# A change to a kernel

A Trainium2 kernel in Tile. Each change is traced through the code before it is run; then its result is given, and at the end why.

## The inputs

From the reference program:

~~~python
D_MODEL = 1024
BATCH = 1
SEQ = 512
DEPTH = 1
HEAD_DIM = 128
HEADS_PER_GROUP = 4
DILATED_GROUPS = ((128, 1), (512, 4), (2048, 16))
N_GROUPS = 3
N_ATTN_HEADS = N_GROUPS * HEADS_PER_GROUP
ATTN_QKV_WIDTH = N_ATTN_HEADS * HEAD_DIM
ATTN_OUT_WIDTH = HEADS_PER_GROUP * HEAD_DIM
BAND_BLOCK = 128
LRU_WIDTH = D_MODEL
LRU_HEADS = 4
LRU_HEAD_DIM = LRU_WIDTH // LRU_HEADS
CONV_WIDTH = 4
LRU_C = 8.0
D_FF = 2816
REL_BUCKETS = 32
REL_MAX_DISTANCE = 2048
NORM_EPS = 1e-6
N_BRANCHES = 2
W_IN_COLS = 3 * ATTN_QKV_WIDTH + 2 * LRU_WIDTH + N_BRANCHES * D_MODEL
kernel_name = "hybrid_dilated_attn_rglru_macaron"
_drawn_inputs = setup_inputs
def setup_inputs(seed: int = 0) -> dict:
    key = jax.random.key(seed)
    ks = jax.random.split(key, 32)
    f32 = jnp.float32
    def w(k, shape, fan_in):
        return jax.random.normal(k, shape, f32) * (fan_in ** -0.5)
    def gain(k):
        return 1.0 + 0.05 * jax.random.normal(k, (DEPTH, D_MODEL), f32)
    a0 = jax.random.uniform(ks[20], (DEPTH, LRU_WIDTH), f32, 0.9, 0.999)
    s = a0 ** (1.0 / LRU_C)
    a_param = jnp.log(s) - jnp.log1p(-s)
    return {
        "x": jax.random.normal(ks[0], (BATCH, SEQ, D_MODEL), f32),
        "ffn1_norm_pre": gain(ks[1]),
        "ffn1_norm_post": gain(ks[2]),
        "ffn1_w_gate": w(ks[3], (DEPTH, D_MODEL, D_FF), D_MODEL),
        "ffn1_w_up": w(ks[4], (DEPTH, D_MODEL, D_FF), D_MODEL),
        "ffn1_w_down": w(ks[5], (DEPTH, D_FF, D_MODEL), D_FF),
        "mix_norm_pre": gain(ks[6]),
        "mix_norm_post": gain(ks[7]),
        "w_in": w(ks[8], (DEPTH, D_MODEL, W_IN_COLS), D_MODEL),
        "rel_bias_table": 0.2 * jax.random.normal(ks[9], (REL_BUCKETS, N_ATTN_HEADS), f32),
        "conv_w": w(ks[10], (DEPTH, CONV_WIDTH, LRU_WIDTH), CONV_WIDTH),
        "conv_b": 0.02 * jax.random.normal(ks[11], (DEPTH, LRU_WIDTH), f32),
        "lru_w_x": w(ks[12], (DEPTH, LRU_HEADS, LRU_HEAD_DIM, LRU_HEAD_DIM), LRU_HEAD_DIM),
        "lru_b_x": 0.02 * jax.random.normal(ks[13], (DEPTH, LRU_HEADS, LRU_HEAD_DIM), f32),
        "lru_w_a": w(ks[14], (DEPTH, LRU_HEADS, LRU_HEAD_DIM, LRU_HEAD_DIM), LRU_HEAD_DIM),
        "lru_b_a": 0.02 * jax.random.normal(ks[15], (DEPTH, LRU_HEADS, LRU_HEAD_DIM), f32),
        "lru_a_param": a_param,
        "w_attn_branch": w(ks[16], (DEPTH, ATTN_OUT_WIDTH, D_MODEL), ATTN_OUT_WIDTH),
        "w_rec_branch": w(ks[17], (DEPTH, LRU_WIDTH, D_MODEL), LRU_WIDTH),
        "w_out": w(ks[18], (DEPTH, D_MODEL, D_MODEL), D_MODEL),
        "ffn2_norm_pre": gain(ks[21]),
        "ffn2_norm_post": gain(ks[22]),
        "ffn2_w_gate": w(ks[23], (DEPTH, D_MODEL, D_FF), D_MODEL),
        "ffn2_w_up": w(ks[24], (DEPTH, D_MODEL, D_FF), D_MODEL),
        "ffn2_w_down": w(ks[25], (DEPTH, D_FF, D_MODEL), D_FF),
    }
def setup_inputs(seed=0):
    import zlib
    import numpy as np
    out = dict(_drawn_inputs(seed))
    spreads = {}
    factors = {'lru_b_x': 8.0, 'lru_b_a': 8.0, 'ffn2_norm_post': 3.566}
    for name, (base, spread) in spreads.items():
        noise = np.random.default_rng([zlib.crc32(name.encode()), seed]).standard_normal(out[name].shape)
        drawn = base * np.exp(spread * noise) if base else spread * noise
        out[name] = __import__('jax').numpy.asarray(drawn.astype(out[name].dtype))
    for name, factor in factors.items():
        out[name] = (out[name] * factor).astype(out[name].dtype)
    return out
~~~

## The kernel

This version passes the check below. Parts that the changes do not touch are left out, as marked.

~~~python
import math
from contextlib import ExitStack
import numpy as np
import concourse.bass as bass
import concourse.tile as tile
from concourse import mybir
from concourse._compat import with_exitstack
F32 = mybir.dt.float32
F32R = mybir.dt.float32r
AF = mybir.ActivationFunctionType
ALU = mybir.AluOpType
AX = mybir.AxisListType
P = 128
T = 512
D = 1024
KC = D // P
NF = 22
FF_PARTS = ((0, 4), (4, 8), (8, 12), (12, 16), (16, 22))
# ... lines 19 to 23 left out
HB = 256
# ... lines 25 to 27 left out
AHEAD = 100
EVAC = 200
NFIRST = 5
WARM = 10
VALUES = (0, 1, 2)
QKB = 6
CB = 6
GATE1 = ((), (0, 1), (2, 3, 4), (5, 6, 7))
# ... lines 36 to 41 stand in the diff
    order = [("std", f) for f in range(NSTD[n])]
    after = {FF_PARTS[a + 1][0] + i: (a, i) for a in SEVEN[n] for i in range(len(SEVEN_STEPS))}
    if 0 not in SEVEN[n]:
        order += [("down", 0, 0), ("down", 0, 1)]
    ready = False
    for f in range(NSTD[n], NF):
        if not ready:
            order.append(("prep", f))
        if f in after:
            order.append(("prepd",) + after[f])
        ready = f + 1 < NF
        if ready:
            order.append(("prep", f + 1))
        if f in after:
            order.append(("seeds",) + after[f])
        order.append(("prod", f))
        if f in after:
            order.append(("down7",) + after[f])
# ... lines 60 to 65 stand in the diff
        for kk in range(part_blocks(a)):
            plan.append((("down", n, a, half, kk), 1024))
    def ffn(n):
        for ev in ffn_order(n):
            if ev[0] == "std":
                plan.append((("gate", n, ev[1]), 1024))
                plan.append((("up", n, ev[1]), 1024))
            elif ev[0] == "prep":
                plan.append((("gu", n, ev[1]), 2048))
            elif ev[0] == "down":
                down(n, *ev[1:])
            elif ev[0] == "prepd":
                for q in SEVEN_RAW[ev[2]]:
                    plan.append((("dq", n, ev[1], q), 1024))
        for half in range(2):
            down(n, len(FF_PARTS) - 1, half)
    def values(g):
        for k in range(4):
            plan.append((("v", g, k), 1024))
    def qk(h):
        for g in range(NG):
            plan.append((("pair", g * 4 + h, 12 + g * 4 + h), 2048))
    ffn(1)
    del plan[:4]
    for k in range(KC):
        plan.insert(k, (("start", k), 512))
    for g in VALUES:
        values(g)
    for h in range(NH):
        qk(h)
    for c in range(0, KC, 2):
        plan.append((("pair", 52 + c, 53 + c), 2048))
    for m in range(KC):
        plan.append((("attn", m), 512))
# ... lines 100 to 110 stand in the diff
        for kk in range(4):
            plan.append((("out", half, kk), 1024))
    ffn(2)
    return plan
def stream_groups():
    groups, cur, w = [], [], 0
    for key, width in stream_plan():
        if w + width > RAW_W or (cur and cur[0][0][0] == "start"):
            groups.append(cur)
            cur, w = [], 0
        cur.append((key, w, width))
        w += width
    groups.append(cur)
# ... lines 124 to 132 left out
def hybrid_layer(ctx: ExitStack, tc: tile.TileContext, xT: bass.AP, xN: bass.AP, wst: bass.AP,
                 first: bass.AP, rows: bass.AP, consts: bass.AP, bias: bass.AP, out: bass.AP):
    nc = tc.nc
    DVE, ACT, PE = nc.vector, nc.scalar, nc.tensor
    cpool = ctx.enter_context(tc.tile_pool(name="cpool", bufs=1))
    bpool = ctx.enter_context(tc.tile_pool(name="bpool", bufs=6))
    wpool = ctx.enter_context(tc.tile_pool(name="wpool", bufs=4))
    tpool = ctx.enter_context(tc.tile_pool(name="tpool", bufs=4))
    npool = ctx.enter_context(tc.tile_pool(name="npool", bufs=1))
    psum = ctx.enter_context(tc.tile_pool(name="psum", bufs=1, space=bass.MemoryType.PSUM))
    dpool = ctx.enter_context(tc.tile_pool(name="dpool", bufs=1, space=bass.MemoryType.DRAM))
# ... lines 144 to 148 left out
    facc = cpool.tile([P, KC, T], F32, name="facc")
    hs = {}
    def new_h():
        hs["t"] = [bpool.tile([P, 4, T], F32, name="h", tag="b") for _ in range(2)]
    def hm(m, sl=slice(0, T)):
        return hs["t"][m // 4][:, m % 4, sl]
    def hb(b, sl=slice(0, D)):
        return hs["t"][b // 2].rearrange("p k t -> p (k t)")[:, b % 2 * D:b % 2 * D + D][:, sl]
# ... lines 157 to 162 left out
    same = cst[:, P:2 * P]
# ... lines 164 to 167 left out
    state = {"g": 0, "i": 0, "off": 0, "raw": None, "ahead": AHEAD}
    def raw_of(key):
        g, i = state["g"], state["i"]
        grp = groups[g]
        if i == 0:
            w = grp[-1][1] + grp[-1][2]
            raw = wpool.tile([P, RAW_W], F32, name="raw", tag="raw", bufs=2)
            src = bass.AP(tensor=wst.tensor, offset=wst.offset + state["off"], ap=[[w, P], [1, w]])
# ... lines 176 to 180 left out
        src = state["raw"][:, o:o + w]
# ... lines 182 to 186 left out
    def fetch(key, slot=None, ahead=0):
        with tc.high_priority(offset=ahead if slot else state["ahead"]):
            src = raw_of(key)
            w = src.shape[-1]
            t = slot() if slot else w8() if w > 512 else w4()
            split(t[:, 0, :w], t[:, 1, :w], src)
            return t[:, 0, :w], t[:, 1, :w]
    def w8():
        return wpool.tile([P, 2, 1024], F32R, name="w8", tag="w8", bufs=4)
    def w4():
        return wpool.tile([P, 2, 512], F32R, name="w4", tag="w4", bufs=2)
    def big(shape, dt=F32R):
        return bpool.tile(shape, dt, name="big", tag="b")
    def fetch_start():
        raws = [wpool.tile([P, RAW_W], F32, name="raw", tag="raw", bufs=2) for _ in range(2)]
# ... lines 202 to 222 left out
    def acc_ps():
        return psum.tile([P, T], F32, name="acc", tag="acc", bufs=5)
    def aux_ps():
        return psum.tile([P, T], F32, name="aux", tag="aux", bufs=3)
# ... lines 227 to 229 left out
        PE.matmul(ps, wh, xh, start=first, stop=False)
        PE.matmul(ps, wh, xl, start=False, stop=False)
        PE.matmul(ps, wl, xh, start=False, stop=last)
    class Act:
        def __init__(self, hi, lo):
            self.hi, self.lo, self.n = hi, lo, len(hi)
# ... lines 236 to 238 left out
    def gemm(ps, wt, x, sl=slice(0, T), ks=None):
        n = x.n
        a, b = k128(wt[0], n), k128(wt[1], n)
        for k in ks or range(n):
            mm3(ps, a[:, k, :], b[:, k, :], x.hi[k][:, sl], x.lo[k][:, sl], k == 0, k == n - 1)
# ... lines 244 to 256 left out
    HALVES = (slice(0, HB), slice(HB, T))
# ... lines 258 to 270 left out
        DVE.scalar_tensor_tensor(v, tot, more, y, op0=ALU.add, op1=ALU.mult)
# ... lines 272 to 291 left out
        with tc.high_priority(offset=EVAC):
# ... lines 293 to 300 left out
        ACT.activation(q, src, AF.Square, accum_out=t)
        return t
    def tokens(ps, ws, x, b, fill=lambda: None, ks=None):
# ... lines 304 to 322 left out
    def last_product(key, nk, x, added, grow, slots, block, fills={}, apart=False):
        sums = {}
        warm(eps)
        for half, fs in enumerate(FHALVES):
# ... lines 327 to 330 left out
            for b in range(4):
# ... lines 332 to 336 left out
                src, y = ps, fb(b, fs)
                if added:
                    DVE.tensor_add(y, ps, y)
                    src = y
# ... lines 341 to 345 left out
    class Boundary:
# ... lines 347 to 349 left out
        def block(self, b, sums):
# ... lines 351 to 353 left out
            r = root([square(hb(b, fs)) for fs in FHALVES], 1.0)
            us = []
            for fs in FHALVES:
                u = tmp("u")
                DVE.scalar_tensor_tensor(u, hb(b, fs), r, self.grow[:, fs], op0=ALU.mult, op1=ALU.mult)
                us.append(u)
            self.u[b] = us
        def turn(self, b):
            for i, u in enumerate(self.u.pop(b)):
# ... lines 363 to 365 left out
                src = ps.rearrange("p (k t) -> p k t", k=4)
                hi, lo = (t[:, :, b * P:(b + 1) * P] for t in (self.his[i], self.los[i]))
                ACT.activation(hi, src, AF.Copy)
                DVE.tensor_sub(lo, src, hi.bitcast(F32))
                ACT.activation(fb(b, FHALVES[i]), ps, AF.Copy)
    def act_of(his, los):
        return Act([his[k // 4][:, k % 4, :] for k in range(8)], [los[k // 4][:, k % 4, :] for k in range(8)])
    def x_forms(gname, r, pool):
        spool[0] = pool
# ... lines 375 to 377 left out
        def form(name, src, tile_=None):
            v = tile_ if tile_ is not None else big([P, 2, 4, HB])
            t[name] = v[:, 0], v[:, 1]
            split(v[:, 0], v[:, 1], src)
# ... lines 382 to 384 left out
        def sum2():
            d[2] = pool.tile([P, 4, HB], F32, name="t2", tag="s", bufs=2)
            DVE.scalar_tensor_tensor(d[2], x11, -1.0, d[1], op0=ALU.mult, op1=ALU.subtract)
        def scaled():
            for m in range(KC):
                DVE.scalar_tensor_tensor(hm(m), hm(m), col(gname, m), r, op0=ALU.mult, op1=ALU.mult)
# ... lines 391 to 399 left out
        def third():
            form("p6", d[2], tx_slot(pool))
            DVE.scalar_tensor_tensor(d[2], d[2], -1.0, x10, op0=ALU.mult, op1=ALU.subtract)
            form("p3", x11)
        def fourth():
            form("p4", d[2])
# ... lines 406 to 419 stand in the diff
            t[name] = tuple(z[i][:, :, HALVES[j]] for z in (his, los))
        def copies():
            for name in ("p1", "p2", "p3"):
                v = big([P, 2, 4, HB])
                for i in range(2):
                    nc.gpsimd.dma_start(v[:, i], t[name][i])
                t[name] = v[:, 0], v[:, 1]
        def form(name, v, src):
            t[name] = tuple(v[:, i].rearrange("p b (k t) -> p k b t", k=4) for i in range(2))
            split(v[:, 0], v[:, 1], src)
        def early():
            if copied:
                copies()
            d[1], d[2] = (pool.tile([P, 2, T], F32, name="ts", tag="s", bufs=2) for _ in range(2))
            DVE.tensor_sub(d[1], quarter(0, 0), x01)
            DVE.scalar_tensor_tensor(d[2], x11, -1.0, d[1], op0=ALU.mult, op1=ALU.subtract)
            DVE.tensor_sub(x01, x11, x01)
        def middle():
            form("p6", slot(), d[2])
            DVE.scalar_tensor_tensor(d[2], d[2], -1.0, x10, op0=ALU.mult, op1=ALU.subtract)
            form("p5", big([P, 2, 2, T]), d[1])
        def late():
            form("p7", big([P, 2, 2, T]), x01)
# ... lines 443 to 453 stand in the diff
            a, b, c, d = w8(), w8(), w8(), w4()
            split(a[:, 0, :], a[:, 1, :], raw[:, 1024:2048])
            DVE.tensor_add(g1, s12[:, 0, :], g1)
            split(b[:, 0, :], b[:, 1, :], s12.rearrange("p s c -> p (s c)"))
            split(c[:, 0, :], c[:, 1, :], raw[:, 0:1024])
            split(d[:, 0, :], d[:, 1, :], g1)
            lo, hi = slice(0, 512), slice(512, 1024)
            return {"p1": a[:, :, lo], "p2": a[:, :, hi], "p6": b[:, :, lo], "p5": b[:, :, hi],
                    "p7": c[:, :, lo], "p4": c[:, :, hi], "p3": d}
    def seventh(t, w, p, ps, start):
        if len(t[p][0].shape) == 4:
            ps = ps.rearrange("q (b t) -> q b t", b=2)
        for k in range(4):
            ks = slice(k * P, (k + 1) * P)
            wh, wl, xh, xl = w[p][:, 0, ks], w[p][:, 1, ks], t[p][0][:, k], t[p][1][:, k]
# ... lines 469 to 486 stand in the diff
        c5 = copy(z)
# ... lines 488 to 502 stand in the diff
            seventh(t, w, p, ps, start)
        def copy(ps):
            c = tpool.tile([P, HB], F32, name="c", tag="c", bufs=CB)
            with tc.high_priority(offset=EVAC):
                ACT.activation(c, ps, AF.Copy)
            return c
        def sum_of(dst, ps, c):
            with tc.high_priority(offset=EVAC):
                DVE.tensor_add(dst, seen(ps), seen(c))
# ... lines 512 to 514 left out
        sum_of(g[0], y, c1)
        product("p6", b, False)
        c6 = copy(b)
        product("p5", z, True)
        c5 = copy(z)
        product("p7", b, False)
        c7 = copy(b)
        sum_of(u[1], c7, c5)
        product("p4", y, True)
        sum_of(u[0], y, c7)
        product("p3", z, False)
        sum_of(g[1], z, c6)
    def ffn(n, x, r, forms_x, apool, pss):
        t, steps = forms_x
        acts, sevens = {}, {}
        def f32r_big():
            return apool.tile([P, 4, T], F32R, name="xf", tag="xf", bufs=4)
        def part_of(f):
            return next(a for a, (f0, f1) in enumerate(FF_PARTS) if f < f1)
        def act_at(f):
            a = part_of(f)
            i = f - FF_PARTS[a][0]
            if a == 0:
                if i == 0:
                    acts[0] = apool.tile([P, 8, T], F32R, name="act", tag="e", bufs=1)
                at = acts[0]
            else:
                if i == 0:
                    acts[a] = apool.tile([P, 4, T], F32R, name="act4", tag="tt", bufs=1)
                elif i % 2 == 0:
# ... lines 545 to 548 left out
        def part(a):
            his, los = zip(*(acts["at", f] for f in range(*FF_PARTS[a])))
            return Act(his, los)
        def into(f, put):
            a = part_of(f)
            if a not in SEVEN[n]:
                u = tmp("u")
                put(u, lambda ap: ap)
                split(*act_at(f), u)
                return
            i = f - FF_PARTS[a][0]
            if i == 0:
                sevens[a] = {"tt": apool.tile([P, 4, 2, HB], F32, name="tt", tag="tt", bufs=1)}
            x = sevens[a]
            tt = x["tt"]
            put(tt[:, i // 2 * 2:i // 2 * 2 + 2, i % 2, :], lambda ap: ap.rearrange("p (q t) -> p q t", q=2))
            q = tt.rearrange("p q j t -> p q (j t)")
            def pair(*ps):
                v = f32r_big().rearrange("p (s c) t -> p s (c t)", s=2)
                for k, p in enumerate(ps):
                    x[p] = v[:, :, k * T:k * T + T]
                return v
            def form(v, src):
                split(v[:, 0], v[:, 1], src)
            if i == (1 if a else 3):
                pair("p1", "p7")
                form(x["p1"], q[:, 0])
                DVE.tensor_sub(q[:, 0], q[:, 0], q[:, 1])
            if i == 3:
                with tc.high_priority(offset=AHEAD):
                    DVE.tensor_sub(q[:, 1], q[:, 3], q[:, 1])
                    form(x["p7"], q[:, 1])
                    two = pair("p6", "p4")
                    v = f32r_big().rearrange("p c t -> p (c t)")
                    x["p5"] = v[:, 0:2 * T].rearrange("p (s t) -> p s t", s=2)
                    form(x["p5"], q[:, 0])
                    DVE.scalar_tensor_tensor(q[:, 0], q[:, 3], -1.0, q[:, 0], op0=ALU.mult, op1=ALU.subtract)
                    DVE.scalar_tensor_tensor(q[:, 1], q[:, 0], -1.0, q[:, 2], op0=ALU.mult, op1=ALU.subtract)
                    form(two, tt[:, 0:2].rearrange("p q j t -> p (q j t)"))
                    form(pair("p2", "p3"), tt[:, 2:4].rearrange("p q j t -> p (q j t)"))
        def std_out(psg, psu, f):
            g = tmp("g")
            if r is None:
                ACT.activation(g, psg, AF.Silu)
                into(f, lambda dst, v: DVE.tensor_mul(dst, v(psu), v(g)))
                return
            u = tmp("u0")
            DVE.tensor_mul(g, psg, r)
            ACT.activation(g, g, AF.Silu)
            DVE.tensor_mul(u, psu, r)
            into(f, lambda dst, v: DVE.tensor_mul(dst, v(u), v(g)))
        def down(a, half):
            ws = [fetch(("down", n, a, half, kk)) for kk in range(part_blocks(a))]
            late = [aux_ps() for _ in range(3)] if half == 0 else []
            if late:
                tokens_late(late, ws, part(a))
            for b in range(4):
                if late:
                    ps = late.pop(0)
                else:
                    ps = aux_ps()
                    tokens(ps, ws, part(a), b)
                ACT.activation(fb(b, FHALVES[half]), ps, AF.Copy)
# ... lines 612 to 623 stand in the diff
            into(f, lambda dst, v: DVE.scalar_tensor_tensor(dst, v(g), -1.0, v(u), op0=ALU.mult, op1=ALU.mult))
        def d_forms(a, i):
            x, w = sevens[a], {}
            def form(name, src):
                w[name] = w8()
                split(w[name][:, 0, :], w[name][:, 1, :], src)
            with tc.high_priority(offset=AHEAD):
                raw = [raw_of(("dq", n, a, q)) for q in SEVEN_RAW[i]]
                if i == 0:
                    x["sum"] = apool.tile([P, 2, D], F32, name="sum", tag="wd", bufs=1)[:, 0, :]
                sd = x["sum"]
                if i == 0:
                    g0, u0 = raw
                    form("p1", g0)
                    DVE.tensor_add(sd, g0, u0)
                    form("p7", sd)
                elif i == 1:
                    u1, = raw
                    form("p4", u1)
                    DVE.tensor_add(sd, sd, u1)
                    form("p6", sd)
                elif i == 2:
                    u0, u1 = raw
                    DVE.tensor_add(u0, u0, u1)
                    form("p5", u0)
                else:
                    g1, = raw
                    form("p2", g1)
                    DVE.tensor_add(sd, sd, g1)
# ... lines 653 to 657 left out
        def quarter(o, half):
            return facc.rearrange("p (b h) t -> p b h t", h=2)[:, o:o + 2, half, :]
        def sum_at(p):
            if p in outs:
                o, half, sign = outs[p]
                return quarter(o, half), sign
            return acts["ea"][:, extra.index(p)], 1.0
# ... lines 665 to 668 left out
        def seed(a, p, k):
            if "ea" not in acts:
                acts["ea"] = apool.tile([P, 4, 2, T], F32, name="ea", tag="e", bufs=1)
            ps = seeded[p, k] = aux_ps()
            if follows(a, p):
                src, sign = sum_at(p)
                ACT.activation(ps, src[:, k], AF.Copy, scale=sign)
        def down7(a, i, w):
            x = sevens[a]
            gs = groups(i)
            for m, (p, k) in enumerate(gs):
# ... lines 680 to 687 left out
                dst, sign = sum_at(p)
# ... lines 689 to 711 left out
        for ev in ffn_order(n):
# ... lines 713 to 730 left out
            elif ev[0] == "down7":
                down7(*ev[1:], forms.pop("d"))
            else:
                prod(ev[1], forms.pop(ev[1]))
        a = len(FF_PARTS) - 1
        return lambda half, kk: ("down", n, a, half, kk), part_blocks(a), part(a)
    def act_two(pool):
        ts = [pool.tile([P, 4, T], F32R, name="xf", tag="xf", bufs=4) for _ in range(4)]
        return ts[:2], ts[2:]
    def spare(pool):
        def of(t):
            return t[:, 0:4, :].rearrange("p (s k) t -> p s (k t)", s=2)
        return {"e": lambda: of(pool.tile([P, 8, T], F32R, name="act", tag="e", bufs=1)),
                "tt": lambda: of(pool.tile([P, 4, T], F32R, name="act", tag="tt", bufs=1)),
                "xf": lambda: of(pool.tile([P, 4, T], F32R, name="xf", tag="xf", bufs=4)),
                "tx": lambda: tx_slot(pool).rearrange("p s k t -> p s (k t)")}
    ff1 = ExitStack()
    ap1 = ff1.enter_context(tc.tile_pool(name="act1", bufs=1))
    new_h()
    u1 = act_of(*act_two(ap1))
    acc = npool.tile([P, T], F32, name="acc", tag="acc", bufs=1)
    warm(eps)
    wu = aux_ps()
    for _ in range(WARM):
        PE.matmul(wu[:, :P], ones, ones, start=True, stop=True)
    wts = fetch_start()
    pss = [acc_ps() for _ in range(4)]
    r1 = npool.tile([P, T], F32, name="r", tag="r", bufs=1)
    for k in range(KC):
        wh, wl, raw = wts[k]
        split(wh, wl, raw)
        pre_norm(u1, "g1a", k, FULL)
        sq_add(acc, lambda s: hm(k, s), FULL, k == 0)
        if k == KC - 1:
            rstd(acc, r1, FULL)
        for j in range(4):
            js = slice(j * P, (j + 1) * P)
            mm3(pss[j], wh[:, js], wl[:, js], u1.hi[k], u1.lo[k], k == 0, k == KC - 1)
    nc.sync.dma_start(cst, consts)
    end1 = ffn(1, u1, r1, x_forms("g1a", r1, ap1), ap1, pss)
    new_h()
    for b in range(4):
        nc.gpsimd.dma_start(hb(b), xN[b])
    grow1, grow2 = gains(ap1, 0, 1)
    um_t = [big([P, 4, T]) for _ in range(4)]
    um = act_of(um_t[:2], um_t[2:])
    kept_m = dpool.tile([4, P, D], F32, name="kept_m")
    bd1 = Boundary(0.5, grow2, um_t[:2], um_t[2:], kept_m)
    def block1(b, sums):
        bd1.block(b, sums)
        if b >= 2:
# ... lines 782 to 787 stand in the diff
        apool = apool_cm.__enter__()
        def nat(ap):
            return ap.rearrange("q (b p r) -> q p b r", b=4, p=4)
        def pbr(ap):
            return ap.rearrange("q (p b r) -> q p b r", p=4, b=4)
        vals = {}
        def values(g, first=False):
            if g:
                vals[g] = apool.tile([P, 4, T], F32, name="vals", tag=f"v{g}")
            else:
                vals[g] = tpl.tile([P, 8, T], F32, name="vals", tag="attn")[:, 0:4, :]
            ws = [fetch(("v", g, k)) for k in range(4)] if first else [None] * 4
            pss = [acc_ps() for _ in range(4)] if g != VALUES[1] else [aux_ps(), aux_ps(), aux_ps(), acc_ps()]
            def part(kk, bs):
                wh, wl = (w.rearrange("p (k c) -> p k c", k=2) for w in ws[kk])
                for b in bs:
                    bl = slice(b * P, (b + 1) * P)
                    for i in range(2):
                        k = 2 * kk + i
                        PE.matmul(pss[b], um.hi[k][:, bl], wh[:, i, :], start=k == 0, stop=False)
                        PE.matmul(pss[b], um.hi[k][:, bl], wl[:, i, :], start=False, stop=False)
                        PE.matmul(pss[b], um.lo[k][:, bl], wh[:, i, :], start=False, stop=k == KC - 1)
# ... lines 810 to 816 left out
            else:
                for kk in range(4):
                    ws[kk] = fetch(("v", g, kk))
                    part(kk, range(4))
                for b in range(4):
                    ACT.activation(vals[g][:, b, :], pss[b], AF.Copy)
            if g == 0:
                nv = apool.tile([P, 4, T], F32, name="vals", tag="vn")
                for b in range(4):
# ... lines 826 to 832 stand in the diff
        steps[0]()
        values(VALUES[1])
        steps[1]()
        values(VALUES[2])
        pairs = [[(g * 4 + hd, 12 + g * 4 + hd) for g in range(NG)] for hd in range(NH)]
        order = [("pair",) + p for ps in pairs for p in ps] + [("pair", 52 + c, 53 + c) for c in range(0, KC, 2)]
        forms = {order[0]: w_forms(order[0])}
        steps[2]()
        def pair_of(key):
            i = order.index(key)
            if i + 1 < len(order):
                forms[order[i + 1]] = w_forms(order[i + 1])
            return forms.pop(key)
        def qk(hd):
            q, k = [], []
            for g in range(NG):
                w = pair_of(("pair",) + pairs[hd][g])
                tq, tk = (apool.tile([P, T], F32, name="qk", tag="qk", bufs=QKB) for _ in range(2))
                if g == 0:
                    seven(t, w, acc_ps()[:, :HB], *([nat(x)[:, 2 * i:2 * i + 2] for i in range(2)] for x in (tq, tk)),
                          seen=lambda ap: ap.rearrange("q (p b r) -> q p b r", p=2, b=4))
                else:
                    seven(t, w, acc_ps()[:, :HB], *([x[:, h] for h in HALVES] for x in (tq, tk)))
                q.append(tq)
                k.append(tk)
            cs = slice(hd * P, (hd + 1) * P)
            return q, k, [vals[g][:, :, cs] for g in range(NG)]
        qkvs = {0: qk(0)}
        scale = -1.0 / math.sqrt(P)
        def attend(hd, heads):
            q, k, vt = heads
            bs = apool.tile([P, 512], F32, name="bs", tag="bs", bufs=1)
            nc.sync.dma_start(bs, bias[hd])
            st = apool.tile([P, 2, NG, 4], F32, name="st", tag="st", bufs=2)
            stn = apool.tile([P, 2, 4], F32, name="stn", tag="stn", bufs=2)
# ... lines 868 to 874 left out
            DVE.scalar_tensor_tensor(p0[0][:, 0:128], sp[0][:, 0:128], scale, bs[:, 128:256],
                                     op0=ALU.mult, op1=ALU.add)
            DVE.scalar_tensor_tensor(p0[0][:, 128:384], sp[0][:, 128:384], scale, bs[:, 0:256],
                                     op0=ALU.mult, op1=ALU.add)
            DVE.scalar_tensor_tensor(p0[1].rearrange("q (b c) -> q b c", b=2),
                                     sp[1].rearrange("q (b c) -> q b c", b=2), scale,
                                     bs[:, None, 0:256].to_broadcast([P, 2, 256]),
                                     op0=ALU.mult, op1=ALU.add)
# ... lines 883 to 920 left out
            e = apool.tile([P, NG, 4], F32, name="e", tag="e", bufs=2)
            DVE.tensor_tensor(e, nm[:, None, :].to_broadcast([P, NG, 4]), st[:, 0], op=ALU.subtract)
            ACT.activation(e, e, AF.Exp)
            d = apool.tile([P, NG, 4], F32, name="d", tag="d", bufs=2)
            DVE.tensor_mul(d, e, st[:, 1])
            tot = apool.tile([P, 4], F32, name="tot", tag="tot", bufs=2)
# ... lines 927 to 930 left out
            w0 = apool.tile([P, 4, 1], F32, name="w0", tag="w0", bufs=2)
# ... lines 932 to 941 left out
            for g in (1, 2):
                pv = pg[g - 1]
                DVE.tensor_mul(pv, pv, e[:, g, :, None].to_broadcast([P, 4, P]))
                pts.append(transposed(3 + g, [pv[:, b, :] for b in range(4)]))
            for b in range(4):
                DVE.tensor_scalar(win[b], win[b], w0[:, b, :], None, op0=ALU.mult)
# ... lines 948 to 955 left out
            for i, (b, j) in enumerate(((0, 0), (1, 0), (1, 1), (2, 1), (2, 2), (3, 2), (3, 3))):
# ... lines 957 to 959 left out
            ACT.activation(attn.hi[hd], om, AF.Copy)
            DVE.tensor_sub(attn.lo[hd], om, attn.hi[hd].bitcast(F32))
        for hd in range(NH):
            attend(hd, qkvs.pop(hd))
            if hd + 1 < NH:
                qkvs[hd + 1] = qk(hd + 1)
        for c in range(0, KC, 2):
            g, u = tmp("g"), tmp("u")
            seven(t, pair_of(("pair", 52 + c, 53 + c)), acc_ps()[:, :HB], [g[:, h] for h in HALVES],
                  [u[:, h] for h in HALVES])
# ... lines 970 to 987 stand in the diff
            return lpool.tile([P, 8], F32, name=name)
        o, w = SMALL["ap"]
        av = sm[:, o:o + w]
        na, ab, ex, zz, z2, po = (s8(n) for n in ("na", "ab", "ex", "zz", "z2", "po"))
        sp4, sp8 = s8("sp4"), s8("sp8")
        DVE.tensor_scalar(na, av, -1.0, None, op0=ALU.mult)
        DVE.tensor_tensor(ab, av, na, op=ALU.min)
        ACT.activation(ex, ab, AF.Exp)
        DVE.tensor_scalar(zz, ex, 2.0, None, op0=ALU.add)
# ... lines 997 to 1003 left out
        DVE.tensor_mul(po, po, zz)
        DVE.tensor_scalar(na, na, 0.0, None, op0=ALU.max)
        DVE.scalar_tensor_tensor(po, po, 2.0, na, op0=ALU.mult, op1=ALU.add)
        DVE.tensor_scalar(sp4, po, 4.0, None, op0=ALU.mult)
        DVE.tensor_scalar(sp8, po, -8.0, None, op0=ALU.mult)
        def ip(ap):
# ... lines 1010 to 1024 stand in the diff
                                                 op0=ALU.mult, op1=ALU.add)
                    split(rec.hi[c], rec.lo[c], xc)
# ... lines 1027 to 1032 stand in the diff
                ge = lpool.tile([P, T], F32, name="ge", tag="ge", bufs=6)
                with tc.high_priority(offset=EVAC):
                    DVE.tensor_copy(ge, ps)
                gels[hd].append(ge)
        def gelus(hds):
            for hd in hds:
                for ge in gels[hd]:
                    ACT.activation(ge, ge, AF.Gelu_apprx_tanh)
        def sigmoids():
            while late:
                c = late.pop(0)
                ACT.activation(sig[:, c, :], sig[:, c, :], AF.Sigmoid)
        def gate1(hd):
            for c in GATE1[hd]:
                ps = acc_ps()
                gemm(ps, fetch(("in", 60 + c)), um)
                with tc.high_priority(offset=EVAC):
                    DVE.tensor_copy(sig[:, c, :], ps)
                late.append(c)
        def gates_of(hd):
            wh, wl = fetch(("lru", hd))
# ... lines 1054 to 1057 left out
            for w, bn in ((1, "ba"), (0, "bx")):
                for j in range(2):
                    ps = aux_ps() if w or not j else acc_ps()
                    for i in range(2):
                        js = slice(j * P, (j + 1) * P)
                        mm3(ps, a_[:, w, i, js], b_[:, w, i, js], rec.hi[2 * hd + i], rec.lo[2 * hd + i],
                            i == 0, i == 1)
                    g = lpool.tile([P, T], F32, name="gt", tag="gt", bufs=6)
                    ACT.activation(g, ps, AF.Sigmoid, bias=col(bn, 2 * hd + j))
                    gs[w, j] = g
            return [gs[1, j] for j in range(2)], [gs[0, j] for j in range(2)]
        def recur(hd, gel, gas, gxs):
            cs = (2 * hd, 2 * hd + 1)
            ths, rs = [tmp("th") for _ in cs], [tmp("r0") for _ in cs]
            for c, th, ga in zip(cs, ths, gas):
                ACT.activation(th, ga, AF.Tanh, scale=sp4[:, c:c + 1])
            for c, r0, ga in zip(cs, rs, gas):
                ACT.activation(r0, ga, AF.Exp, scale=sp8[:, c:c + 1])
            for r0, th, ga in zip(rs, ths, gas):
                ACT.activation(r0, r0, AF.Copy, bias=0.5, scale=0.5)
                DVE.scalar_tensor_tensor(ga, th, 1.0, r0, op0=ALU.add, op1=ALU.mult)
                DVE.scalar_tensor_tensor(r0, ga, 2.0, r0, op0=ALU.subtract, op1=ALU.mult)
                DVE.tensor_mul(ga, th, r0)
            for c, gx in zip(cs, gxs):
                DVE.tensor_mul(gx, gx, sig[:, c, :])
            for th in ths:
                ACT.activation(th, th, AF.Sqrt)
            for ga in gas:
                ACT.activation(ga, ga, AF.Copy, bias=1.0, scale=2.0)
            for c, r0, th, ga, gx, ge in zip(cs, rs, ths, gas, gxs, gel):
                DVE.scalar_tensor_tensor(th, th, -2.0, r0, op0=ALU.mult, op1=ALU.mult)
                DVE.tensor_mul(gx, gx, th)
# ... lines 1090 to 1097 stand in the diff
                {"conv": conv, "branch": branch, "gate1": gate1}[what](hd)
                if what == "branch" and hd % 2:
                    gelus((hd - 1, hd))
        sigmoids()
        state["ahead"] = AHEAD
        lpool_cm.__exit__(None, None, None)
        mg = act_big("mg")
        wts, pss = [fetch(("rec", c)) for c in range(3)], [acc_ps() for _ in range(3)]
        for ks in (range(6), (6,), (7,)):
            for wt, ps in zip(wts, pss):
                gemm(ps, wt, rec, ks=ks)
        for c in range(KC):
            if c < 3:
                ps = pss[c]
            else:
                ps = acc_ps()
                gemm(ps, fetch(("rec", c)), rec)
# ... lines 1115 to 1120 stand in the diff
    kept = dpool.tile([4, P, D], F32, name="kept")
    grow3, grow4 = gains(ap2, 2, 3)
    bd2 = Boundary(1.0, grow4, his, los, kept)
    slots = [spare(ap2)[i] for i in ("e", "tt", "tx")] + [w8]
    last_product(lambda half, kk: ("out", half, kk), 4, mg, False, grow3, slots, bd2.block,
                 {(1, 3): lambda: (bd2.turn(0), bd2.turn(1))})
    keys = [(w, 2, i) for i in range(NSTD[2]) for w in ("gate", "up")]
    pss = gemm_first(keys[:NFIRST], u2, [spare(ap2)["tx"]],
                     {3: [lambda: bd2.turn(2)], 4: [lambda: bd2.turn(3)]})
    end2 = ffn(2, u2, None, forms_of(u2, his, los, ap2, True), ap2, pss)
    new_h()
    for b in range(4):
        nc.gpsimd.dma_start(hb(b), kept[b])
    grow5, _ = gains(ap2, 4)
    def block2(b, sums, z):
        r = root(sums, 0.5)
        for fs, y in zip(FHALVES, (fb(b, FHALVES[0]), z)):
            DVE.scalar_tensor_tensor(hb(b, fs), y, r, hb(b, fs), op0=ALU.mult, op1=ALU.add)
            nc.sync.dma_start(out[b][:, fs], hb(b, fs))
# ... lines 1140 to 1147 left out
def _bias(table):
# ... lines 1149 to 1157 left out
    for hd in range(NH):
        for g, (sl, s, d, m) in enumerate(((slice(0, 256), s0, 1, m0), (slice(256, 384), s1, 4, m1),
                                           (slice(384, 512), s1, 4, m2))):
            vals = table[:, g * 4 + hd][_bucket(np.maximum(s, 0) * d)]
            res[hd, :, sl] = np.where(m, vals, np.float32(NEG))
# ... lines 1163 to 1172 left out
def _block(key, a):
# ... lines 1174 to 1176 left out
    if kind in ("down", "out"):
        if kind == "out":
            w, r0, half = a["w_out"], key[2] * 2 * P, key[1]
        else:
            w, r0, half = a[f"ffn{key[1]}_w_down"], (FF_PARTS[key[2]][0] + key[4] * 2) * P, key[3]
        return w[r0:r0 + 2 * P, half * T:(half + 1) * T].reshape(2, P, T).transpose(1, 0, 2)
    if kind == "dq":
        half, i = "gu".index(key[3][0]), int(key[3][1])
# ... lines 1185 to 1204 left out
def kernel(**inputs):
# ... lines 1206 to 1215 left out
        parts.append(np.concatenate([_block(k, a).reshape(P, w) for k, _, w in grp], axis=1).reshape(-1))
# ... lines 1217 to 1227 left out
    args = [nc.dram_tensor(n, v.shape, mybir.dt.from_np(v.dtype), kind="ExternalInput").ap()
            for n, v in arrays.items()]
    args.append(nc.dram_tensor("out_0_dram", (4, P, D), F32, kind="ExternalOutput").ap())
# ... lines 1231 to 1236 left out
~~~

## The check

Each version is built for the chip and then run in the instruction-level simulator with its race detector on. The run must end, and the outputs must be finite and agree with the reference within bounds. A version can fail by a data race, a semaphore race, a deadlock, NaN or inf, wrong values, a read of memory that it has not written, or a refusal by the build. The simulator fills memory that was never written with NaN and refuses most reads of bytes that still belong to an earlier tile. Tile gives a tile its slot at its first write; tiles of one tag take their slots in the order in which the code first writes them, while other ready work may be reordered; a deadlock over slots is found when the kernel is built.

## Change 1, to the kernel above

~~~diff
--- before.py
+++ after.py
@@ -36,6 +36,8 @@
 LRU_ORDER = (("conv", 0), ("branch", 0), ("branch", 1), ("conv", 1), ("gates", 0), ("branch", 2), ("conv", 2),
              ("gates", 1), ("gate1", 1), ("branch", 3), ("gates", 2), ("conv", 3), ("gate1", 2), ("gates", 3),
              ("gate1", 3))
+PAIRED = LRU_ORDER[:4]
+COLUMN = {"conv": 36, "branch": 44, "gate1": 60}
 SEVEN_STEPS = (("p1", "p7"), ("p4", "p6"), ("p5",), ("p2", "p3"))
 SEVEN_RAW = (("g0", "u0"), ("u1",), ("u0", "u1"), ("g1",))
 def ffn_order(n):
@@ -60,6 +62,9 @@
     return order
 def part_blocks(a):
     return (FF_PARTS[a][1] - FF_PARTS[a][0]) // 2
+def pair_key(what, h):
+    c = COLUMN[what] + 2 * h
+    return "pair", c, c + 1
 def stream_plan():
     plan = []
     def down(n, a, half):
@@ -100,11 +105,11 @@
     for what, h in LRU_ORDER:
         if what == "gates":
             plan.append((("lru", h), 1024))
+        elif (what, h) in PAIRED:
+            plan.append((pair_key(what, h), 2048))
         else:
-            cs = GATE1[h] if what == "gate1" else (2 * h, 2 * h + 1)
-            o = {"conv": 36, "branch": 44, "gate1": 60}[what]
-            for c in cs:
-                plan.append((("in", o + c), 1024))
+            for c in GATE1[h] if what == "gate1" else (2 * h, 2 * h + 1):
+                plan.append((("in", COLUMN[what] + c), 1024))
     for m in range(KC):
         plan.append((("rec", m), 1024))
     for half in range(2):
@@ -406,14 +411,18 @@
         return t, [scaled, first, second, third, fourth]
     def tx_slot(pool, bufs=1):
         return pool.tile([P, 2, 4, HB], F32R, name="tx", tag="tx", bufs=bufs)
-    def forms_of(x, his, los, pool, copied):
+    def forms_of(x, his, los, pool, copied, rb=None):
         spool[0] = pool
         fx = facc.rearrange("p k t -> p (k t)").rearrange("p (b c) -> p b c", b=4)
         def quarter(i, j):
             return fx[:, 2 * j:2 * j + 2, i * T:i * T + T]
+        two = []
         def slot():
-            return tx_slot(pool, 1 if copied else 2).rearrange("p s k t -> p s (k t)").rearrange(
-                "p s (b c) -> p s b c", b=2)
+            if not copied and not two:
+                two.extend(rb()[:, 4 * i:4 * i + 4, :].rearrange("p (s j) t -> p s j t", s=2) for i in range(2))
+            if two:
+                return two.pop(0)
+            return tx_slot(pool).rearrange("p s k t -> p s (k t)").rearrange("p s (b c) -> p s b c", b=2)
         x01, x10, x11 = quarter(0, 1), quarter(1, 0), quarter(1, 1)
         t, d = {}, {}
         for name, i, j in (("p1", 0, 0), ("p2", 1, 0), ("p3", 1, 1)):
@@ -443,11 +452,12 @@
             form("p4", big([P, 2, 2, T]) if copied else slot(), d[2])
         return t, [early, middle, late]
     spool = [None]
-    def w_forms(key):
-        with tc.high_priority(offset=AHEAD):
+    def w_forms(key, s12=None):
+        with tc.high_priority(offset=state["ahead"]):
             raw = raw_of(key)
             u0, u1, g0, g1 = (raw[:, i * 512:(i + 1) * 512] for i in range(4))
-            s12 = spool[0].tile([P, 2, 512], F32, name="s12", tag="s", bufs=2)
+            if s12 is None:
+                s12 = spool[0].tile([P, 2, 512], F32, name="s12", tag="s", bufs=2)
             DVE.tensor_add(s12[:, 1, :], u0, u1)
             DVE.tensor_add(s12[:, 0, :], s12[:, 1, :], g0)
             DVE.tensor_add(u0, u0, g0)
@@ -469,18 +479,14 @@
             PE.matmul(ps, wh, xh, start=start and k == 0, stop=False, skip_group_check=True)
             PE.matmul(ps, wh, xl, start=False, stop=False, skip_group_check=True)
             PE.matmul(ps, wl, xh, start=False, stop=k == 3, skip_group_check=True)
-    def seven_on(t, w, g, u):
+    def seven_on(t, w, g0, g1, u0, u1):
         b, z, y, v = (acc_ps()[:, :HB] for _ in range(4))
-        lo, hi = HALVES
         def copy(ps, dst=None):
             if dst is None:
                 dst = tpool.tile([P, HB], F32, name="c", tag="c", bufs=CB)
             with tc.high_priority(offset=EVAC):
                 ACT.activation(dst, ps, AF.Copy)
             return dst
-        def sum_of(dst, ps, c):
-            with tc.high_priority(offset=EVAC):
-                DVE.tensor_add(dst, ps, c)
         seventh(t, w, "p1", b, True)
         copy(b, y)
         seventh(t, w, "p5", z, True)
@@ -488,15 +494,14 @@
         seventh(t, w, "p6", b, False)
         c6 = copy(b)
         seventh(t, w, "p2", y, False)
-        ACT.activation(g[:, lo], y, AF.Silu)
+        g0(y)
         seventh(t, w, "p7", b, False)
         copy(b, v)
-        sum_of(u[:, hi], b, c5)
+        u1(b, c5)
         seventh(t, w, "p3", z, False)
-        sum_of(g[:, hi], z, c6)
-        ACT.activation(g[:, hi], g[:, hi], AF.Silu)
+        g1(z, c6)
         seventh(t, w, "p4", v, False)
-        return v
+        u0(v)
     def seven(t, w, z, g, u, seen=lambda ap: ap):
         b, y = acc_ps()[:, :HB], acc_ps()[:, :HB]
         def product(p, ps, start):
@@ -612,12 +617,21 @@
         def prod(f, w):
             g, u = tmp("g"), tmp("u")
             if f >= FIRST_ON[n]:
-                v = seven_on(t, w, g, u)
-                def put(dst, view):
-                    for q, (h, src) in enumerate(zip(HALVES, (v, u[:, HALVES[1]]))):
-                        DVE.scalar_tensor_tensor(dst[:, q] if len(dst.shape) == 3 else dst[:, h], g[:, h], -1.0, src,
-                                                 op0=ALU.mult, op1=ALU.mult)
-                into(f, put)
+                lo, hi = HALVES
+                def g1(z, c6):
+                    with tc.high_priority(offset=EVAC):
+                        DVE.tensor_add(g[:, hi], z, c6)
+                    ACT.activation(g[:, hi], g[:, hi], AF.Silu)
+                def u1(b, c5):
+                    with tc.high_priority(offset=EVAC):
+                        DVE.tensor_add(u[:, hi], b, c5)
+                def u0(v):
+                    def put(dst, view):
+                        for q, (h, src) in enumerate(zip(HALVES, (v, u[:, hi]))):
+                            DVE.scalar_tensor_tensor(dst[:, q] if len(dst.shape) == 3 else dst[:, h], g[:, h], -1.0,
+                                                     src, op0=ALU.mult, op1=ALU.mult)
+                    into(f, put)
+                seven_on(t, w, lambda y: ACT.activation(g[:, lo], y, AF.Silu), g1, u0, u1)
                 return
             seven(t, w, acc_ps()[:, :HB], [g[:, h] for h in HALVES], [u[:, h] for h in HALVES])
             ACT.activation(g, g, AF.Silu)
@@ -782,6 +796,10 @@
             bd1.turn(b - 2)
     last_product(*end1, True, grow1, [spare(ap1)[i] for i in ("xf", "e", "tx")], block1)
     ff1.close()
+    kpool_cm = tc.tile_pool(name="keep", bufs=1)
+    kpool = kpool_cm.__enter__()
+    def rec_half():
+        return kpool.tile([P, 8, T], F32R, name="rb", tag="rb")
     with ExitStack() as mx:
         tpl = mx.enter_context(tc.tile_pool(name="attn_out", bufs=1))
         apool_cm = tc.tile_pool(name="attention", bufs=1)
@@ -826,7 +844,7 @@
                     for p in range(4):
                         nc.gpsimd.dma_start(nv[32 * p:32 * p + 32, b, :], vals[g][32 * b:32 * b + 32, p, :])
                 vals[g] = nv
-        t, steps = forms_of(um, um_t[:2], um_t[2:], apool, False)
+        t, steps = forms_of(um, um_t[:2], um_t[2:], apool, False, rec_half)
         values(VALUES[0], True)
         attn_t = tpl.tile([P, 8, T], F32R, name="attn", tag="attn")
         attn = Act([attn_t[:, i, :] for i in range(4)], [attn_t[:, 4 + i, :] for i in range(4)])
@@ -970,18 +988,25 @@
             ACT.activation(facc[:, c, :], g, AF.Sigmoid)
             ACT.activation(facc[:, c + 1, :], u, AF.Sigmoid, scale=-1.0)
         apool_cm.__exit__(None, None, None)
-        new_h()
-        for b in range(4):
-            nc.gpsimd.dma_start(hb(b), kept_m[b])
         for c in range(KC):
             ps = acc_ps()
             gemm(ps, fetch(("attn", c)), attn)
             DVE.tensor_mul(facc[:, c, :], ps, facc[:, c, :])
     with ExitStack() as mx:
         rpool = mx.enter_context(tc.tile_pool(name="rec", bufs=1))
-        rec_t = rpool.tile([P, 16, T], F32R, name="rec")
-        rec = Act([rec_t[:, i, :] for i in range(8)], [rec_t[:, 8 + i, :] for i in range(8)])
+        rec_t = rpool.tile([P, 8, T], F32R, name="rec")
+        rec = Act([rec_t[:, i, :] for i in range(4)], [rec_t[:, 4 + i, :] for i in range(4)])
+        rec.n = KC
         sig = rpool.tile([P, KC, T], F32, name="sig")
+        paired = {}
+        def prepare(i):
+            paired[PAIRED[i]] = w_forms(pair_key(*PAIRED[i]), sig[:, 4 + i % 2 * 2:6 + i % 2 * 2, :])
+        def pair_next(key):
+            if PAIRED.index(key) + 1 < len(PAIRED):
+                prepare(PAIRED.index(key) + 1)
+            return paired.pop(key)
+        prepare(0)
+        state["ahead"] = EVAC + AHEAD
         lpool_cm = tc.tile_pool(name="lru", bufs=1)
         lpool = lpool_cm.__enter__()
         def s8(name):
@@ -1010,15 +1035,39 @@
             return ap.rearrange("q (i p) -> q p i", p=4)
         def pi(ap):
             return ap.rearrange("q (p i) -> q p i", p=4)
+        def pairs_to(w, g, u, view, half):
+            def up(dst, ps, sign):
+                with tc.high_priority(offset=EVAC):
+                    if sign > 0:
+                        DVE.tensor_copy(half(dst, 0), view(ps))
+                    else:
+                        DVE.tensor_scalar(half(dst, 0), view(ps), -1.0, None, op0=ALU.mult)
+            def low(dst, ps, c, sign):
+                with tc.high_priority(offset=EVAC):
+                    if sign > 0:
+                        DVE.tensor_add(half(dst, 1), view(ps), view(c))
+                    else:
+                        DVE.scalar_tensor_tensor(half(dst, 1), view(ps), -1.0, view(c), op0=ALU.mult, op1=ALU.subtract)
+            seven_on(t, w, lambda y: up(g, y, 1), lambda z, c: low(g, z, c, 1), lambda v: up(u, v, -1),
+                     lambda b, c: low(u, b, c, -1))
         def conv(hd):
+            xrs = {}
+            def xr_of(c):
+                xrs[c] = lpool.tile([P, 3 + T], F32, name="xr", tag="xr", bufs=2)
+                DVE.memset(xrs[c][:, 0:3], 0.0)
+                return ip(xrs[c][:, 3:])
+            if ("conv", hd) in PAIRED:
+                w = pair_next(("conv", hd))
+                pairs_to(w, *(xr_of(2 * hd + i) for i in range(2)), lambda ap: ap.rearrange("q (p i) -> q p i", p=2),
+                         lambda x, i: x[:, 2 * i:2 * i + 2, :])
             for c in (2 * hd, 2 * hd + 1):
-                ps = acc_ps()
-                gemm(ps, fetch(("in", 36 + c)), um)
-                xr = lpool.tile([P, 3 + T], F32, name="xr", tag="xr", bufs=2)
-                DVE.memset(xr[:, 0:3], 0.0)
-                xc = sig[:, c, :]
+                if c not in xrs:
+                    ps = acc_ps()
+                    gemm(ps, fetch(("in", 36 + c)), um)
+                    with tc.high_priority(offset=EVAC):
+                        DVE.tensor_copy(xr_of(c), pi(ps))
+                xr, xc = xrs[c], sig[:, c, :]
                 with tc.high_priority(offset=EVAC):
-                    DVE.tensor_copy(ip(xr[:, 3:]), pi(ps))
                     ACT.activation(xc, xr[:, 3:], AF.Identity, bias=col("cb", c), scale=col("cw", 3 * 8 + c))
                     for t in (2, 1, 0):
                         DVE.scalar_tensor_tensor(xc, xr[:, t:t + T], col("cw", t * 8 + c), xc,
@@ -1027,6 +1076,11 @@
         gels, late = {}, []
         def branch(hd):
             gels[hd] = []
+            if ("branch", hd) in PAIRED:
+                w = pair_next(("branch", hd))
+                gels[hd] = [lpool.tile([P, T], F32, name="ge", tag="ge", bufs=6) for _ in range(2)]
+                pairs_to(w, *gels[hd], lambda ap: ap, lambda x, i: x[:, HALVES[i]])
+                return
             for c in (2 * hd, 2 * hd + 1):
                 ps = acc_ps()
                 gemm(ps, fetch(("in", 44 + c)), um)
@@ -1090,8 +1144,14 @@
                 DVE.tensor_tensor_scan(th, ga, gx, 0.0, op0=ALU.mult, op1=ALU.add)
                 DVE.tensor_mul(pi(ge), ip(th), pi(ge))
                 split(rec.hi[c], rec.lo[c], ge)
-        state["ahead"] = EVAC + AHEAD
         for what, hd in LRU_ORDER:
+            if len(paired) == 0 and rec.hi[4:] == [] and (what, hd) not in PAIRED:
+                rec_t = rec_half()
+                rec.hi += [rec_t[:, i, :] for i in range(4)]
+                rec.lo += [rec_t[:, 4 + i, :] for i in range(4)]
+                new_h()
+                for b in range(4):
+                    nc.gpsimd.dma_start(hb(b), kept_m[b])
             if what == "gates":
                 recur(hd, gels.pop(hd), *gates_of(hd))
             else:
@@ -1115,6 +1175,7 @@
             DVE.tensor_mul(sig[:, c, :], ps, sig[:, c, :])
             DVE.tensor_add(sig[:, c, :], sig[:, c, :], facc[:, c, :])
             split(mg.hi[c], mg.lo[c], sig[:, c, :])
+    kpool_cm.__exit__(None, None, None)
     ap2 = ctx.enter_context(tc.tile_pool(name="act2", bufs=1))
     his, los = act_two(ap2)
     u2 = act_of(his, los)
~~~

### Trace

1. Hunks in order.
- Constants: `PAIRED = LRU_ORDER[:4]`, which is conv 0, branch 0, branch 1, conv 1, and `COLUMN`.
- `pair_key` yields a key of two adjacent columns.
- `stream_plan` emits 2048-wide pair blocks for those four steps.
- `forms_of` gains `rb`; its `slot()` takes p6 and p4 from `rb` instead of tag "tx" with bufs 2.
- `w_forms` gains `s12` and uses `state["ahead"]`.
- `seven_on` takes four output callbacks; `prod` supplies them for the FFN.
- A pool "keep" (bufs=1) with `rec_half()`: [P, 8, T], tag "rb".
- `new_h` and the `kept_m` loads move into the LRU loop.
- `rec_t` shrinks to 8 rows; the other half comes from `rec_half()`.
- `pairs_to`, `conv` and `branch` get a paired path.
- `kpool` closes before `act2` opens.

2. Stream order. The plan after the attn blocks is conv 0 (36,37), branch 0 (44,45), branch 1 (46,47), conv 1 (38,39), then ("lru", 0). The code calls `prepare(0)` after the last ("attn", m) fetch. `conv(0)` prepares index 1, `branch(0)` index 2, `branch(1)` index 3, and `conv(1)` nothing, since 3 + 1 < 4 is false. Then `gates_of(0)` fetches lru 0. The orders agree.

3. Signs. The FFN forms -g·u and the 52+c gates apply `scale=-1.0` to u, so u leaves the products negated. `up(u, v, -1)` multiplies by -1; `low(u, b, c, -1)` computes (-ps) - c. Both undo the sign. The g outputs use copy and add. Values are consistent.

4. Conv views. `ps` is [P, 256], viewed with p=2 as [P, 2, 128]. The destination `ip(xr[:, 3:])` is [P, 4, 128], and `half` picks rows 0:2 or 2:4, also [P, 2, 128]. The old `pi(ps)` put columns 0..255 in p = 0, 1, so the halves match. VectorE reads one PSUM operand in each instruction and writes fp32 to SBUF, which is legal. `xr` has two live tiles for bufs=2, each with `memset` of columns 0:3.

5. Scratch in sig. `s12` is sig rows 4:6 for i = 0, 2 and rows 6:8 for i = 1, 3. Conv 0 writes rows 0, 1 and conv 1 rows 2, 3. Rows 4:6 are next written by conv 2 and rows 6:8 by conv 3, after the paired steps, and Tile orders these writes against the earlier reads. No clash.

6. Are seeded PSUM columns safe in `seven_on`? `copy(b, y)` writes y by ScalarE and p2 accumulates with start=False. The Trainium skill's PSUM page says such a matmul adds only where the written bit is set. The gemms over ("attn", c) write full [P, T] acc tiles just before, eight over five slots, and the 52+c pairs write columns 0:256 before that. The printed lines do not fix which slot each tile takes; a wrong bit looks unlikely.

7. The rec halves. `rec.hi` starts with 4 entries and `rec.n = KC`. Conv 0 and 1 use indices 0 to 3. At ("gates", 0), `paired` is empty and `rec.hi[4:] == []`, so four entries are appended before conv 2 uses 4 and 5. `new_h` then takes two "b" slots beside the four `um_t` tiles; p5 and p7 held them, and their last reads are in conv 1, already traced. This ordering closes.

8. The replaced slots of p6 and p4. The new lines are:
`two.extend(rb()[:, 4 * i:4 * i + 4, :].rearrange("p (s j) t -> p s j t", s=2) for i in range(2))`.
The argument is a generator expression. How often does `rb()` run? Only the iterable `range(2)` is evaluated once; the element expression is evaluated on each trip. Trip i=0 calls `rec_half()` and takes rows 0:4 of a first tile, A. Trip i=1 calls `rec_half()` again and takes rows 4:8 of a second tile, B. Nothing caches the tile: `return kpool.tile([P, 8, T], F32R, name="rb", tag="rb")`.

9. Do A and B share storage? The pool is `tc.tile_pool(name="keep", bufs=1)` and both carry tag "rb", so there is one slot of 8·512·4 = 16384 bytes. `middle()` calls `slot()` first: `two` receives the A and B views, pop(0) gives the A view, and `form("p6", slot(), d[2])` writes A. `late()` pops the B view and `form("p4", ..., d[2])` writes B. Using different row ranges does not help, because a slot is held by a whole tile. B's first write therefore needs A's release.

10. When is A released? After all its readers. These are the `seventh(t, w, "p6", ...)` matmuls of every `qk`, of the four 52+c pairs, and of conv 0, branch 0, branch 1 and conv 1, since the same `t` serves all. Can these finish without p4? In `seven`, `product("p4", y, True)` follows in the same call, and `sum_of(u[0], y, c7)` reads its result; y's acc bank and the w8 tile `c` (`"p4": c[:, :, hi]`) stay held until p4 has run.

11. Run it. First `qk(0)`, g=0: p1, p2, p6, p5 and p7 can run from `um_t`, A, p5 and p7. The p4 matmul needs B written, so y keeps its acc slot and `c` its w8 slot. The second pair has its weights prepared in the remaining w8 slots; each later pair again pins a `c` and a y. With w8 bufs=4 and acc bufs=5 the supply ends after a few pairs. Attention for head 0 also needs the u[0] halves of k from p4. The last p6 reader of A, in conv 1, lies far beyond. So B's write waits for A's release, A's release waits for p6 in later products, and those wait for slots and results that p4 must free, which needs B.

12. Could reordering break the cycle? Running every p6 early would need weight and raw slots for all 20 paired products (12 qk, 4 gates, 4 new), with two raw slots and four w8. It cannot. Before the change, tag "tx" with bufs=2 gave p6 and p4 separate slots. The third `rec_half()` call, at gates 0, is traced after all of this and does not matter.

13. Remaining places. `kpool` opens after `ff1.close()` and closes after the rec stack, so nesting is proper. Its 16 KiB replaces two 8 KiB tx tiles in attention and half of `rec_t` later, so space does not grow. The FFN callbacks keep their operands and order.

14. Weighing. The PSUM bits of step 6 are only a remote possibility at run time. The two tiles on the single "rb" slot are certain on every schedule and are met while slots are assigned during the build. The forecast is a slot deadlock: p4's form waits for p6's tile, whose later readers wait for p4.

Verdict before the run: it deadlocks (chance of passing: 4 in 100).

### Result

The version deadlocked.

~~~text
DeadlockException: Deadlock detected!
Tile bs_5071 (needed by I-5072, InstDMACopy from kernel.py::883) is waiting for a slot of tag 'bs' (without tag= or offset=, a tile's tag is its name) of pool 'attention' (bufs=1); all of that tag's slots are held by bs_4594.
Tile h_7305 (needed by I-7307, InstDMACopy from kernel.py::1154) is waiting for a slot of tag 'b' of pool 'bpool' (bufs=6); all of that tag's slots are held by big_3383, big_3384, big_3385, big_3386, big_4086, big_4229.
Tile rb_4082 (needed by I-4232, InstActivation from kernel.py::226) is waiting for a slot of tag 'rb' (without tag= or offset=, a tile's tag is its name) of pool 'keep' (bufs=1); all of that tag's slots are held by rb_4081.
Tile raw_4831 (needed by I-4832, InstDMACopy from kernel.py::181) is waiting for a slot of tag 'raw' (without tag= or offset=, a tile's tag is its name) of pool 'wpool' (bufs=2); all of that tag's slots are held by raw_4474, raw_4711.
Tile qk_4730 (needed by I-4761, InstTensorTensor from kernel.py::516) is waiting for a slot of tag 'qk' (without tag= or offset=, a tile's tag is its name) of pool 'attention' (bufs=6); all of that tag's slots are held by qk_4253, qk_4254, qk_4373, qk_4374, qk_4493, qk_4494.
Tile w8_4482 (needed by I-4489, InstActivation from kernel.py::226) is waiting for a slot of tag 'w8' (without tag= or offset=, a tile's tag is its name) of pool 'wpool' (bufs=4); all of that tag's slots are held by w8_4218, w8_4242, w8_4362, w8_4481.
Tile acc_4732 (needed by I-4776, InstMatmult from kernel.py::479) is waiting for a slot of tag 'acc' (without tag= or offset=, a tile's tag is its name) of pool 'psum' (bufs=5); all of that tag's slots are held by acc_4257, acc_4377, acc_4497, acc_4733, acc_4734.
If the tiles on a line above must be live at the same time, raise bufs= for their tag or give some of them another tag.
  line 1292, in kernel: with _tile.TileContext(nc) as tc:
~~~

## Trying a fix

Step 8 found the double `rb()` call and step 9 the single slot. In the message `rb_4082` is the tile whose last four rows p4 needs, and `rb_4081`, held for p6, occupies the one "rb" slot of pool 'keep'. One `rb()` must supply both views.

~~~diff
--- before.py
+++ after.py
@@ -420,5 +420,6 @@
         def slot():
             if not copied and not two:
-                two.extend(rb()[:, 4 * i:4 * i + 4, :].rearrange("p (s j) t -> p s j t", s=2) for i in range(2))
+                both = rb()
+                two.extend(both[:, 4 * i:4 * i + 4, :].rearrange("p (s j) t -> p s j t", s=2) for i in range(2))
             if two:
                 return two.pop(0)
~~~

p6 and p4 become disjoint rows of one tile, so p4's form waits for no release. The slot count and the 16 KiB of "keep" stay unchanged. The tile from the next `rec_half()` is first written by conv 2, after the last paired product in conv 1. What remains is a fault the deadlock hid: the paired conv and branch steps, their scratch in `sig`, or the PSUM bits under `copy(b, y)`. Their printed order and signs agree, so a pass is likely. Chance of passing: 86 in 100.

The patched version passed the check.

The patched version passed, so the slot cycle is gone and the faults feared in the forecast did not show in the simulator; the version was not run on a chip. The patch cures the fault for the check. It adds no ordering and gives up no part of the change. The one other `rec_half()` call, in the LRU loop, is guarded by `rec.hi[4:] == []` and runs once, after the last paired product is traced, so it needs no mending.

## Why change 1 failed

The rule is Tile's: each `tile()` call makes its own tile, and an SBUF tag, such as "rb" here, can hold no more live tiles than its `bufs`. A tile beyond that count waits for a release, and the wait is a deadlock where that release needs the waiting tile, as it did here.

On a chip. The build stops while the instructions are being ordered, so no program exists and nothing reaches a chip.

The trace in hindsight. Step 8 decided it, by asking how often `rb()` runs inside the generator; steps 9 to 11 followed the single slot to the stall, and the deadlock bore them out.

Step 6 left the slot assignment open and ended on a guess ("looks unlikely"). The patched version keeps the seeded accumulators, so its pass settles that doubt for the simulator only. The same pass supports steps 2 to 5, 7 and 13 (order, signs, views, scratch rows, rec halves, space), though it tested none of them alone.

To carry over. When a change cuts several views from one pool tile in a loop, generator or comprehension, check whether the allocating call runs on each trip. If it does, count the tiles that must be live at the same time against the tag's `bufs`.
